# Building the gate-weighted diagonal matrices for the expert sums on the Vector engine instead of the Scalar engine

A Trainium2 kernel in raw Bass, reviewed for correctness before it was run.

## The reference

~~~python
import math
import jax, jax.numpy as jnp
from jax import lax
import numpy as np
D_MODEL = 1024
BATCH = 1
SEQ = 256
DEPTH = 2
N_MIXERS = 2
N_GLA_LAYERS = (DEPTH + 1) // 2
N_DIFF_LAYERS = DEPTH // 2
RMS_EPS = 1e-6
GLA_HEADS = 4
GLA_DK = D_MODEL // 2 // GLA_HEADS
GLA_DV = D_MODEL // GLA_HEADS
GLA_GATE_RANK = 16
GLA_TAU = 16.0
GLA_CHUNK = 64
GLA_QK = GLA_HEADS * GLA_DK
GLA_V = GLA_HEADS * GLA_DV
GLA_IN = 2 * GLA_QK + 2 * GLA_V + GLA_GATE_RANK
DIFF_HEADS = D_MODEL // 128
DIFF_DH = 64
DIFF_DV = 2 * DIFF_DH
DIFF_QK = 2 * DIFF_HEADS * DIFF_DH
DIFF_VW = DIFF_HEADS * DIFF_DV
DIFF_IN = 2 * DIFF_QK + DIFF_VW
ROPE_DIMS = DIFF_DH // 4
ROPE_THETA = 500000.0
Q_BLOCK = 128
PEER_HEADS = 8
PEER_NKEYS = 128
PEER_N_EXPERTS = PEER_NKEYS * PEER_NKEYS
PEER_DKEY = 128
PEER_TOPK = 16
PEER_TOKEN_BLOCK = 128
kernel_name = "hybrid_gla_diffattn_peer"
def rmsnorm(x, g):
    xf = x.astype(jnp.float32)
    y = xf * lax.rsqrt(jnp.mean(xf * xf, axis=-1, keepdims=True) + RMS_EPS)
    return (y * g.astype(jnp.float32)).astype(x.dtype)
def gla_mixer(h, w_in, w_gate_up, b_gate, g_norm, w_out):
    B, S, _ = h.shape
    nC = S // GLA_CHUNK
    proj = h @ w_in
    q, k, v, r, glr = jnp.split(
        proj, [GLA_QK, 2 * GLA_QK, 2 * GLA_QK + GLA_V, 2 * GLA_QK + 2 * GLA_V], axis=-1)
    glog = jax.nn.log_sigmoid((glr @ w_gate_up + b_gate).astype(jnp.float32)) / GLA_TAU
    def heads(t, d):
        return t.reshape(B, nC, GLA_CHUNK, GLA_HEADS, d).transpose(0, 3, 1, 2, 4)
    q = heads(q, GLA_DK) * (GLA_DK ** -0.5)
    k = heads(k, GLA_DK)
    v = heads(v, GLA_DV)
    cum = jnp.cumsum(heads(glog, GLA_DK), axis=3)
    last = cum[:, :, :, -1:, :]
    mid = cum[:, :, :, GLA_CHUNK // 2 - 1:GLA_CHUNK // 2, :]
    a = jnp.einsum('bhncd,bhnjd->bhncj', q * jnp.exp(cum - mid), k * jnp.exp(mid - cum))
    causal = jnp.tril(jnp.ones((GLA_CHUNK, GLA_CHUNK), dtype=bool))
    a = jnp.where(causal, a, 0.0)
    o_intra = jnp.einsum('bhncj,bhnjv->bhncv', a, v)
    kv = jnp.einsum('bhncd,bhncv->nbhdv', k * jnp.exp(last - cum), v)
    chunk_decay = jnp.exp(last[:, :, :, 0, :]).transpose(2, 0, 1, 3)
    def step(state, inp):
        dec, kv_c = inp
        return dec[..., None] * state + kv_c, state
    init = jnp.zeros((B, GLA_HEADS, GLA_DK, GLA_DV), kv.dtype)
    _, states = lax.scan(step, init, (chunk_decay, kv))
    o_inter = jnp.einsum('bhncd,nbhdv->bhncv', q * jnp.exp(cum), states)
    o = (o_intra + o_inter).transpose(0, 2, 3, 1, 4).reshape(B, S, GLA_HEADS, GLA_DV)
    o = rmsnorm(o, g_norm).reshape(B, S, GLA_V) * jax.nn.silu(r.astype(jnp.float32))
    return o.astype(h.dtype) @ w_out
def rope_partial(t, cos, sin):
    half = ROPE_DIMS // 2
    x1, x2, rest = t[..., :half], t[..., half:ROPE_DIMS], t[..., ROPE_DIMS:]
    return jnp.concatenate([x1 * cos - x2 * sin, x2 * cos + x1 * sin, rest], axis=-1).astype(t.dtype)
def diff_mixer(h, positions, w_in, lq1, lk1, lq2, lk2, g_norm, w_out, lambda_init):
    B, S, _ = h.shape
    nQ = S // Q_BLOCK
    proj = h @ w_in
    q, k, v = jnp.split(proj, [DIFF_QK, 2 * DIFF_QK], axis=-1)
    q = q.reshape(B, S, 2 * DIFF_HEADS, DIFF_DH)
    k = k.reshape(B, S, 2 * DIFF_HEADS, DIFF_DH)
    v = v.reshape(B, S, DIFF_HEADS, DIFF_DV)
    inv_freq = ROPE_THETA ** (-jnp.arange(0, ROPE_DIMS, 2, dtype=jnp.float32) / ROPE_DIMS)
    ang = positions.astype(jnp.float32)[..., None] * inv_freq
    cos, sin = jnp.cos(ang)[:, :, None, :], jnp.sin(ang)[:, :, None, :]
    q = rope_partial(q, cos, sin) * (DIFF_DH ** -0.5)
    k = rope_partial(k, cos, sin)
    q = q.reshape(B, S, DIFF_HEADS, 2, DIFF_DH)
    k = k.reshape(B, S, DIFF_HEADS, 2, DIFF_DH)
    lam = (jnp.exp(jnp.sum(lq1.astype(jnp.float32) * lk1.astype(jnp.float32)))
           - jnp.exp(jnp.sum(lq2.astype(jnp.float32) * lk2.astype(jnp.float32)))
           + lambda_init)
    qb = q.reshape(B, nQ, Q_BLOCK, DIFF_HEADS, 2, DIFF_DH).transpose(1, 0, 2, 3, 4, 5)
    key_idx = jnp.arange(S)
    def block(args):
        q_blk, i = args
        s = jnp.einsum('bqhmd,bkhmd->bhmqk', q_blk, k).astype(jnp.float32)
        q_idx = i * Q_BLOCK + jnp.arange(Q_BLOCK)
        mask = key_idx[None, :] <= q_idx[:, None]
        p = jax.nn.softmax(jnp.where(mask, s, -jnp.inf), axis=-1)
        attn = p[:, :, 0] - lam * p[:, :, 1]
        return jnp.einsum('bhqk,bkhv->bqhv', attn.astype(v.dtype), v)
    o = lax.map(block, (qb, jnp.arange(nQ)))
    o = o.transpose(1, 0, 2, 3, 4).reshape(B, S, DIFF_HEADS, DIFF_DV)
    o = rmsnorm(o, g_norm) * (1.0 - lambda_init)
    return o.reshape(B, S, DIFF_VW) @ w_out
def peer(h, w_query, sub_keys, expert_u, expert_v):
    B, S, D = h.shape
    tokens = h.reshape(-1, PEER_TOKEN_BLOCK, D)
    def block(x_blk):
        T = x_blk.shape[0]
        qry = (x_blk @ w_query).reshape(T, PEER_HEADS, 2, PEER_DKEY)
        scores = jnp.einsum('thpd,hpnd->thpn', qry, sub_keys).astype(jnp.float32)
        top_s, top_i = lax.top_k(scores, PEER_TOPK)
        cand_s = top_s[:, :, 0, :, None] + top_s[:, :, 1, None, :]
        cand_i = top_i[:, :, 0, :, None] * PEER_NKEYS + top_i[:, :, 1, None, :]
        cand_s = cand_s.reshape(T, PEER_HEADS, PEER_TOPK * PEER_TOPK)
        cand_i = cand_i.reshape(T, PEER_HEADS, PEER_TOPK * PEER_TOPK)
        best_s, best_pos = lax.top_k(cand_s, PEER_TOPK)
        idx = jnp.take_along_axis(cand_i, best_pos, axis=-1)
        gate = jax.nn.softmax(best_s, axis=-1)
        u = expert_u[idx]
        act = jax.nn.gelu(jnp.einsum('thkd,td->thk', u, x_blk), approximate=False)
        vsel = expert_v[idx]
        return jnp.einsum('thk,thkd->td', (gate * act).astype(vsel.dtype), vsel)
    return lax.map(block, tokens).reshape(B, S, D)
def setup_inputs(seed: int = 0) -> dict:
    key = jax.random.key(seed)
    ks = jax.random.split(key, 24)
    f32 = jnp.float32
    D = D_MODEL
    def nrm(k, shape, scale):
        return jax.random.normal(k, shape, f32) * scale
    x = jax.random.normal(ks[0], (BATCH, SEQ, D), f32)
    positions = jnp.broadcast_to(jnp.arange(SEQ, dtype=jnp.int32)[None, :], (BATCH, SEQ))
    return {
        "x": x,
        "positions": positions,
        "norm_mix": 1.0 + nrm(ks[1], (DEPTH, D), 0.02),
        "norm_ffn": 1.0 + nrm(ks[2], (DEPTH, D), 0.02),
        "norm_final": 1.0 + nrm(ks[3], (D,), 0.02),
        "gla_w_in": nrm(ks[4], (N_GLA_LAYERS, D, GLA_IN), D ** -0.5),
        "gla_w_gate_up": nrm(ks[5], (N_GLA_LAYERS, GLA_GATE_RANK, GLA_QK), GLA_GATE_RANK ** -0.5),
        "gla_b_gate": nrm(ks[6], (N_GLA_LAYERS, GLA_QK), 0.1),
        "gla_norm": 1.0 + nrm(ks[7], (N_GLA_LAYERS, GLA_HEADS, GLA_DV), 0.02),
        "gla_w_out": nrm(ks[8], (N_GLA_LAYERS, GLA_V, D), GLA_V ** -0.5),
        "diff_w_in": nrm(ks[9], (N_DIFF_LAYERS, D, DIFF_IN), D ** -0.5),
        "diff_lambda_q1": nrm(ks[10], (N_DIFF_LAYERS, DIFF_DH), 0.1),
        "diff_lambda_k1": nrm(ks[11], (N_DIFF_LAYERS, DIFF_DH), 0.1),
        "diff_lambda_q2": nrm(ks[12], (N_DIFF_LAYERS, DIFF_DH), 0.1),
        "diff_lambda_k2": nrm(ks[13], (N_DIFF_LAYERS, DIFF_DH), 0.1),
        "diff_norm": 1.0 + nrm(ks[14], (N_DIFF_LAYERS, DIFF_HEADS, DIFF_DV), 0.02),
        "diff_w_out": nrm(ks[15], (N_DIFF_LAYERS, DIFF_VW, D), DIFF_VW ** -0.5),
        "peer_w_query": nrm(ks[16], (DEPTH, D, PEER_HEADS * 2 * PEER_DKEY), D ** -0.5),
        "peer_sub_keys": nrm(ks[17], (DEPTH, PEER_HEADS, 2, PEER_NKEYS, PEER_DKEY), PEER_DKEY ** -0.5),
        "peer_u": nrm(ks[18], (DEPTH, PEER_N_EXPERTS, D), D ** -0.5),
        "peer_v": nrm(ks[19], (DEPTH, PEER_N_EXPERTS, D), PEER_HEADS ** -0.5),
    }
def reference(x, positions, norm_mix, norm_ffn, norm_final,
              gla_w_in, gla_w_gate_up, gla_b_gate, gla_norm, gla_w_out,
              diff_w_in, diff_lambda_q1, diff_lambda_k1, diff_lambda_q2, diff_lambda_k2,
              diff_norm, diff_w_out,
              peer_w_query, peer_sub_keys, peer_u, peer_v):
    h = x
    for i in range(DEPTH):
        hn = rmsnorm(h, norm_mix[i])
        j = i // N_MIXERS
        if i % N_MIXERS == 0:
            mix = gla_mixer(hn, gla_w_in[j], gla_w_gate_up[j], gla_b_gate[j],
                            gla_norm[j], gla_w_out[j])
        else:
            lambda_init = 0.8 - 0.6 * math.exp(-0.3 * i)
            mix = diff_mixer(hn, positions, diff_w_in[j], diff_lambda_q1[j], diff_lambda_k1[j],
                             diff_lambda_q2[j], diff_lambda_k2[j], diff_norm[j], diff_w_out[j],
                             lambda_init)
        h = h + mix.astype(h.dtype)
        ff = peer(rmsnorm(h, norm_ffn[i]), peer_w_query[i], peer_sub_keys[i], peer_u[i], peer_v[i])
        h = h + ff.astype(h.dtype)
    return rmsnorm(h, norm_final)
_drawn_inputs = setup_inputs
def setup_inputs(seed=0):
    import zlib
    import numpy as np
    out = dict(_drawn_inputs(seed))
    spreads = {}
    factors = {'norm_final': 3.006, 'diff_lambda_q1': 6.422, 'diff_norm': 3.406}
    for name, (base, spread) in spreads.items():
        noise = np.random.default_rng([zlib.crc32(name.encode()), seed]).standard_normal(out[name].shape)
        drawn = base * np.exp(spread * noise) if base else spread * noise
        out[name] = __import__('jax').numpy.asarray(drawn.astype(out[name].dtype))
    for name, factor in factors.items():
        out[name] = (out[name] * factor).astype(out[name].dtype)
    return out
~~~

## The kernel before

This version passed the check below.

Parts that the change does not touch are left out, as marked.

~~~python
import math
from contextlib import ExitStack
import numpy as np
import concourse.bass as bass
from concourse import mybir
P = 128
D = 1024
KD = D // P
SEQ = 256
NT = SEQ // P
EPS = 1e-6
NEG = -3.0e38
BANK = 512
GH, GDK, GDV, GCH, GRANK, GTAU = 4, 128, 256, 64, 16, 16.0
NCH = SEQ // GCH
DH, DDH, DDV = 8, 64, 128
ROPE, THETA = 16, 500000.0
PH, NK, TOPK = 8, 128, 16
HP = 2 * PH
SLOTS = PH * TOPK
PICKS = NT * SLOTS
NEXP = NK * NK
DIAGS = 8
LIST = 2 * TOPK
LISTS = SLOTS // LIST
TILES = 2 * NT
ROWS = TILES * SLOTS
FILL_NS = 1000
START = (0, 128, 256, 384)
BASE = (134, 262)
FINAL = 414
LANDED = 4
AHEAD = 7
TICKS = ROWS + LANDED + 4
IN_T, IN_STEP, TURN = 5, 0.65, 1.5
HEAD = 2
IN_END = [IN_T + KD * IN_STEP * (b + 1) + (TURN if b > 3 else 0) for b in range(6)]
ATT_T = IN_END[5] + TURN
NORM_O = ATT_T + DH * HEAD + 2
OUT_T = NORM_O + 3
OUT_END = [OUT_T + 1 + KD * IN_STEP * (b + 1) for b in range(2)]
FFN_T = OUT_END[1] + 1
Q_T, Q_STEP = FFN_T + 4.5, 0.16
Q_END = [Q_T + 4 * KD * Q_STEP * (b + 1) for b in range(4)]
SEARCH_T, PAIR_T = Q_END[0] + 3, 16
SEARCH = [0, 6, 28, 50, 66, 84, 100, 112] + [t + SEARCH_T + PAIR_T * b for t in BASE for b in range(LISTS)]
SEARCH[10], SEARCH[11] = BASE[1] + 2, BASE[1] + IN_END[1] + 2
GATE_LAG, SETTLE_FIRST = 4, 8
ADD_T, HN2_T = (8, 10), 12
QUERY_T, QUERY_TICKS = {2: 10, 3: 22, 4: 38, 5: 56, 6: 74, 7: 90}, 14
TURN2_T = 16
ANGLES_T = 112
UNITS = (("q", 0), ("q", 1), ("k", 0), ("k", 1), ("v", 0), ("v", 1), ("r", 0), ("r", 1), ("v", 2), ("out", 0),
# ... lines 54 to 68 left out
GROUPS = groups()
SUM_T = [first + size + LANDED + j for first, size in GROUPS for j in range(size)]
WBLK = KD * 512
A_Q, A_K, A_V, A_R, A_HX, A_KEYT = 24576, 25600, 26624, 28672, 28672, 30720
A_WQ = 8192
A_AT, A_ST, A_KN = (2560, 0), (3072, 512, 1536), 4096
A_QRY, A_SC = 2560, (3072, 3584, 0, 512)
A_HN, A_CAND, A_EQ = 26624, 28672, 29184
A_TS, A_TI, A_TIF, A_BS, A_BP, A_PAF, A_IJ, A_SM, A_GG = 24576, 24832, 25088, 25344, 25472, 25600, 25856, 26112, 26128
A_PA = A_TI
A_HALF = (0, 2048, 16384, 18432)
A_GAIN, A_RT, A_DV, A_KT, A_KEYT1, A_FINAL = 22528, 23552, 26624, 28672, 30720, 30720
ROW = 2 * D
EARLY = ("raw0", "raw1", 6144, 4096, "work0", "work1", "work2", "work3")
LATE = (8192, 10240, 12288, 14336, 20480, "raw0", "raw1", 6144, 4096)
def homes():
    home, turn, before, last, used = [], [], [], {}, {}
    for n in range(ROWS):
        at = EARLY[n % len(EARLY)] if n < SLOTS else LATE[(n - SLOTS) % len(LATE)]
        home.append(at)
        turn.append(used.get(at, 0))
# ... lines 90 to 92 left out
HOME, TURNS, BEFORE = homes()
def trunk_kernel(nc, x, positions, norm_mix, norm_ffn, norm_final,
# ... lines 95 to 99 left out
    ALU, ACT, AX = mybir.AluOpType, mybir.ActivationFunctionType, mybir.AxisListType
    ctx = ExitStack()
    with ctx:
        def sb(name, shape, dt=f32):
            return ctx.enter_context(nc.sbuf_tensor(name, shape, dt))
        sems = {}
        def S(name):
            if name not in sems:
                sems[name] = ctx.enter_context(nc.semaphore(name))
# ... lines 109 to 112 left out
        raw = sb("raw", [P, 4, D])
        ident = sb("ident", [P, P])
        iota = sb("iota", [P, TOPK])
        causalT = sb("causalT", [P, P])
# ... lines 117 to 127 left out
        bank_all = ctx.enter_context(nc.psum_tensor("banks", [P, 8 * BANK], f32))
# ... lines 129 to 134 left out
        G_MIX, G_GLA, G_DIFF, G_BG, N_GAINS = 0, 16, 24, 32, 36
        ST_SS, ST_V, ST_Y, ST_T, ST_DEC = 0, 8, 16, 24, 32
        words = hnT[:].rearrange("p m k t -> p (m k t)")
        dots, acts, weights, places = (words[:, k * PICKS:(k + 1) * PICKS] for k in range(4))
        diags = g_e3
        def x1(unit, off=0, n=D):
            return work[:, unit * D + off:unit * D + off + n]
        X_HX, X_T, X_Q, X_K, X_QT, X_S, X_P, X_TMP = range(8)
        X_ATT, X_O, X_SQ, X_QRY, X_SC, X_CAND, X_EQ = X_HX, X_Q, X_K, X_Q, X_QT, X_P, X_HX
# ... lines 144 to 165 left out
        def _(sp):
# ... lines 167 to 186 left out
            sp.dma_start(ar(A_GAIN, D), norm_ffn[1].rearrange("(a n) -> a n", a=1).broadcast_to([P, D])
                         ).then_inc(S("gffn1_loaded"), 16)
            def load_halves(m, first, w, blocks):
                for j in range(2 * blocks):
                    n = 24 * m + first + j
                    if n == 0:
                        sp.wait_ge(S("listed"), NT * LISTS)
# ... lines 194 to 211 left out
        def _(pool):
            pool.memset(ident[:], 0.0).then_inc(S("const0"), 1)
            pool.wait_ge(S("const0"), 1)
            pool.affine_select(out=ident[:], in_=ident[:], compare_op=ALU.not_equal, fill=1.0,
                               base=0, pattern=[[-1, P]], channel_multiplier=1
                               ).then_inc(S("ident_ready"), 1)
# ... lines 218 to 243 left out
            for n in range(ROWS):
                if n % LIST == 0:
                    pool.wait_ge(S("listed"), n // LIST + 1)
                if n == 3:
                    pool.wait_ge(S("kv_done"), 3)
# ... lines 249 to 252 left out
                if BEFORE[n] >= 0:
                    pool.wait_ge(S("v_used"), BEFORE[n] + 1)
                o = n % PICKS
                pool.indirect_dma_start(
                    pair(n), None, table,
# ... lines 258 to 260 left out
        def _(pe):
            pe.wait_ge(S("ident_ready"), 1)
            pe.wait_ge(S("small_loaded"), 16 * 5)
            nc.tensor.transpose(bank(7)[:, 0:N_GAINS], gain_rows[:], ident[0:N_GAINS, 0:N_GAINS]
                                ).then_inc(S("gains_transposed"), 1)
            def hx_transposes():
                for m, b in ((0, 0), (0, 1), (1, 0), (0, 2), (1, 1), (0, 3), (1, 2), (1, 3)):
                    if b == 0:
                        pe.wait_ge(S(f"hx{m}_ready"), 1)
                    for k in (2 * b, 2 * b + 1):
                        last = nc.tensor.transpose(
                            bank_all[:, k * SEQ + m * P:k * SEQ + (m + 1) * P],
                            ar(A_HX + m * D + k * P, P), ident[:])
                    if m:
                        last.then_inc(S("hx_transposed"), 1)
# ... lines 276 to 293 left out
            def turned_heads(kind, n, beside=None):
                blk = "qk".index(kind)
                if n == 0 and blk:
                    pe.wait_ge(S(f"win_loaded{blk}"), 16)
                dst = unit(kind, n)
                for j in range(2):
                    for k in range(KD):
                        if n == 0 and blk == 0 and j == 0 and k % 4 == 0:
                            pe.wait_ge(S("win_bottom_loaded" if k else "win_top_loaded"), 16)
                        w = ar(blk * WBLK + k * 512 + (2 * n + j) * P, P)
                        last = nc.tensor.matmul(dst[:, j * SEQ:(j + 1) * SEQ].rearrange("p (m t) -> p m t", m=NT), w,
                                                hnT[:, :, k, :], start=(k == 0), stop=(k == KD - 1))
                    if j == 0 and beside:
                        beside()
                last.then_inc(S(f"{kind}_done"), 1)
# ... lines 309 to 329 left out
            def gla_scores():
                pe.wait_ge(S("klT_ready"), 1)
                for m in range(NT):
                    for hh in range(GH):
                        last = nc.tensor.transpose(bank(2 + m)[:, hh * P:(hh + 1) * P],
                                                   g_e4[:, hh * SEQ + m * P:hh * SEQ + (m + 1) * P], ident[:])
                last.then_inc(S("kn_transposed"), 1)
                for m in range(NT):
# ... lines 338 to 357 left out
            def gla_out(m):
# ... lines 359 to 363 left out
                for hh in range(GH):
# ... lines 365 to 367 left out
                    for n in parts:
                        r0 = GCH * (n % 2)
                        last = nc.tensor.matmul(
# ... lines 371 to 373 left out
                            skip_group_check=True)
                last.then_inc(S("gla_o_done"), 1)
            def o_transposes(m):
                if m:
# ... lines 378 to 380 left out
                for k in range(KD):
                    if k % 4 == 0:
                        pe.wait_ge(S("o_ready"), 2 * m + k // 4 + 1)
                    last = nc.tensor.transpose(bank_all[:, k * P:(k + 1) * P], ar(A_R + m * D + k * P, P), ident[:])
                    if k % 4 == 3:
                        last.then_inc(S("o_transposed"), 1)
            def hn2_transposes(m):
                for k in range(KD):
                    if k % 4 == 0:
                        pe.wait_ge(S("hn2_ready"), 2 * m + k // 4 + 1)
                    last = nc.tensor.transpose(bank_all[:, 2 * BANK + k * P:2 * BANK + (k + 1) * P],
                                               hrows[:, m, k * P:(k + 1) * P], ident[:])
                    if k % 4 == 3:
                        last.then_inc(S("hn2_transposed"), 1)
            def query(m, b, beside=None):
# ... lines 396 to 399 left out
                for g in range(4):
# ... lines 401 to 405 left out
                    if g == 3:
                        last.then_inc(S("query_done"), 1)
                    if g == 0 and beside:
                        beside()
            def scores(m, b):
# ... lines 411 to 419 left out
            def expert_sum(n):
                tile = n // SLOTS
                if n % SLOTS == 0 and tile >= NT:
                    pe.wait_ge(S("h_updated"), 2 * (tile - NT + 1))
                pe.wait_ge(S("diag_ready"), n + 1)
                wait_landed(pe, n)
                for half in range(2):
                    last = nc.tensor.matmul(bank(2 * (tile % NT) + half),
                                            diags[:, n % DIAGS * P:(n % DIAGS + 1) * P],
                                            v_row(n)[:, half * 512:(half + 1) * 512],
                                            start=(n % SLOTS == 0), stop=(n % SLOTS == SLOTS - 1))
                last.then_inc(S("v_used"), 1)
            summed = 0
            def at(t):
                nonlocal summed
                while summed < ROWS and SUM_T[summed] < int(t):
                    expert_sum(summed)
                    summed += 1
            halves = 0
            def block1(t, dst):
                nonlocal halves
                for k in range(KD):
                    at(t + IN_STEP * (k + 1))
# ... lines 443 to 450 left out
            def turn(src, b, done):
                for k in range(KD):
                    last = nc.tensor.transpose(bank_all[:, b * BANK + k * P:b * BANK + (k + 1) * P],
                                               src[:, k * P:(k + 1) * P], ident[:])
                last.then_inc(S(done), 1)
            def diff(m, t):
# ... lines 457 to 468 left out
                def attn_transposes(n):
# ... lines 470 to 472 left out
                    for kt in range(m + 1):
                        last = nc.tensor.transpose(bank(2 * m + n % 2)[:, kt * P:(kt + 1) * P],
                                                   x1(X_ATT, n % 2 * 256 + kt * P, P), ident[:])
                    last.then_inc(S("attn_transposed"), 1)
                def outputs(n):
# ... lines 478 to 484 left out
                    last.then_inc(S("diff_o_done"), 1)
                first = m * DH
                for k in range(DH + 2):
                    at(t + HEAD * k)
                    if k < DH:
                        scores(first + k)
                    if k >= 2:
                        outputs(first + k - 2)
                    at(t + HEAD * k + 1)
                    if 1 <= k <= DH:
                        attn_transposes(first + k - 1)
            def layer1(m):
                t = BASE[m]
# ... lines 498 to 543 left out
            def query1(m, b, t):
                nonlocal halves
                for j in range(2):
                    pe.wait_ge(S(f"half_loaded{(halves + j) % 4}"), 16 * ((halves + j) // 4 + 1))
                for g in range(4):
                    for k in range(KD):
                        at(t + Q_STEP * (KD * g + k + 1))
                        w = A_HALF[(halves + k // (KD // 2)) % 4] + k % (KD // 2) * 512 + g * P
                        last = nc.tensor.matmul(bank(4 + b)[:, g * P:(g + 1) * P], ar(w, P), x1(X_T, k * P, P),
                                                start=(k == 0), stop=(k == KD - 1))
                    if g == 0 and b:
                        scores1(m, b - 1)
                last.then_inc(S("half_used"), 2)
# ... lines 557 to 597 left out
        def _(act):
            A = nc.scalar.activation
# ... lines 600 to 611 left out
            def hx_rows():
# ... lines 613 to 616 left out
                act.wait_ge(S("gains_transposed"), 1)
                A(gains[:], bank(7)[:, 0:N_GAINS], ACT.Copy).then_inc(S("gains_ready"), 1)
                root(1, NT)
                act.wait_ge(S("scale_ready"), 1)
                A(ar(A_HX + D, D), h[:, 1, :], ACT.Copy, scale=stat[:, ST_Y + 1:ST_Y + 2]).then_inc(S("hx1_ready"), 1)
            def hx_turned():
                act.wait_ge(S("gains_ready"), 1)
                for k in (0, 1, 4, 5):
                    act.wait_ge(S("hx_transposed"), k // 2 + 1)
                    A(hnT[:, :, k, :], bank_all[:, k * SEQ:(k + 1) * SEQ].rearrange("p (m t) -> p m t", m=NT), ACT.Copy,
                      scale=gains[:, G_MIX + k:G_MIX + k + 1]).then_inc(S("hnT_act"), 1)
            def gate_low_out():
                act.wait_ge(S("gate_inner_done"), 1)
                A(gate_low, bank(4)[0:GRANK, 0:SEQ], ACT.Copy).then_inc(S("gate_low_ready"), 1)
            def unit_out(kind, n, dst, function=ACT.Copy, scale=1.0):
                act.wait_ge(S(f"{kind}_done"), n + 1)
                A(dst, bank(unit_bank(kind, n)), function, scale=scale).then_inc(S(f"{kind}_out"), 1)
            def q_out(n):
                unit_out("q", n, ar(A_Q + n * 512, 512), scale=GDK ** -0.5)
            def k_out(n):
                unit_out("k", n, ar(A_K + n * 512, 512))
# ... lines 638 to 654 left out
            def gla_exp():
                act.wait_ge(S("act_chain"), 1)
                A(g_t, g_t, ACT.Exp, scale=-1.0).then_inc(S("act_chain"), 1)
            def gla_ln():
                act.wait_ge(S("act_chain"), 2)
                A(g_t, g_t, ACT.Ln, bias=1.0).then_inc(S("ln_ready"), 1)
            def gla_exps():
                act.wait_ge(S("x1_ready"), 1)
                A(g_e1, g_x, ACT.Exp, scale=1 / GTAU).then_inc(S("exps_ready"), 1)
                act.wait_ge(S("exps_ready"), 1)
                A(g_e2, g_x, ACT.Exp, scale=-1 / GTAU).then_inc(S("exps_ready"), 1)
                A(g_e3[:], g_cum, ACT.Exp, scale=1 / GTAU).then_inc(S("exps_ready"), 1)
                last_cum = g_cum.rearrange("p (g c) -> p g c", c=GCH)[:, :, GCH - 1]
                A(stat[:, ST_DEC:ST_DEC + GH * NCH], last_cum, ACT.Exp, scale=1 / GTAU).then_inc(S("exps_ready"), 1)
                act.wait_ge(S("x2_ready"), 1)
                A(g_e4, g_t, ACT.Exp, scale=1 / GTAU).then_inc(S("exps_ready"), 1)
            def gla_keys():
                act.wait_ge(S("kn_transposed"), 1)
                A(ar(A_KN, 1024), bank(2, 2), ACT.Copy).then_inc(S("kn_ready"), 1)
            def squared(m):
                return ar(A_HN + D, D) if m else raw[:, 0, :]
            def o_squares(m):
                act.wait_ge(S("gla_o_done"), m + 1)
                for hh in range(GH):
                    last = A(squared(m)[:, hh * GDV:(hh + 1) * GDV],
                             bank_all[:, 2 * BANK + hh * GDV:2 * BANK + (hh + 1) * GDV], ACT.Square,
                             accum_out=stat[:, ST_SS + hh:ST_SS + hh + 1])
                last.then_inc(S("o_squares"), 1)
            def o_root(m):
                act.preload_act_table(ACT.Sqrt)
                root(2 + 2 * m, GH)
            def o_turned(m, ks):
                for k in ks:
                    act.wait_ge(S("o_transposed"), 2 * m + k // 4 + 1)
                    A(hnT[:, m, k, :], bank_all[:, k * P:(k + 1) * P], ACT.Copy,
                      scale=gains[:, G_GLA + k:G_GLA + k + 1]).then_inc(S(("oT_low", "oT_high")[k // 4]), 1)
            def squares2(m):
                act.wait_ge(S("out_out"), 2 * m + 2)
                A(squared(m), h[:, m, :], ACT.Square, accum_out=stat[:, ST_SS:ST_SS + 1]
                  ).then_inc(S("squares_summed"), 1)
                root(3 + 2 * m, 1)
            def hn2_turned(m, half):
                act.wait_ge(S("hn2_transposed"), 2 * m + half + 1)
                A(ar(A_HN + m * D + half * 512, 512), bank(2 + half), ACT.Copy).then_inc(S("hn2T_ready"), 1)
            def sincos():
                act.wait_ge(S("angles_ready"), 1)
                A(ar(A_RT, 64), ar(A_RT, 64), ACT.Sin).then_inc(S("sincos_ready"), 1)
            def lam_exps():
                act.wait_ge(S("lam_dots"), 1)
                A(stat[:, 50:52], stat[:, 48:50], ACT.Exp).then_inc(S("lam_exps"), 1)
            def gate_exps(n):
                act.wait_ge(S("gate_args"), n + 1)
                gg = ar(A_GG + n * LIST % PICKS, LIST)
                A(gg, gg, ACT.Exp).then_inc(S("gate_exps"), 1)
                act.preload_act_table(ACT.Gelu)
            ticks = acted = raised = 0
            def expert_weights(g):
                first, size = GROUPS[g]
                o = first % PICKS
                act.wait_ge(S("u_dotted"), first + size)
                A(acts[:, o:o + size], dots[:, o:o + size], ACT.Gelu).then_inc(S("gelu_done"), 1)
                act.wait_ge(S("settled"), first // LIST + 1)
                act.wait_ge(S("gelu_done"), g + 1)
                for n in range(first, first + size):
                    o = n % PICKS
                    A(weights[:, o:o + 1], acts[:, o:o + 1], ACT.Copy, scale=ar(A_GG + o, 1)
                      ).then_inc(S("weighted"), 1)
                for n in range(first, first + size):
                    o = n % PICKS
                    if n == 0:
                        act.wait_ge(S("gla_o_done"), NT)
                    if n >= DIAGS:
                        act.wait_ge(S("v_used"), n - DIAGS + 1)
                    act.wait_ge(S("weighted"), n + 1)
                    A(diags[:, n % DIAGS * P:(n % DIAGS + 1) * P], ident[:], ACT.Copy, scale=weights[:, o:o + 1]
                      ).then_inc(S("diag_ready"), 1)
            def at(t):
                nonlocal ticks, acted, raised
                while ticks < int(t):
                    while raised < TILES * LISTS and needed_at(raised) <= ticks:
                        gate_exps(raised)
                        raised += 1
                    while acted < len(GROUPS) and sum(GROUPS[acted]) - 1 + LANDED <= ticks:
                        expert_weights(acted)
                        acted += 1
                    ticks += 1
            def evicted(dst, src, done, scale=1.0):
                A(dst, src, ACT.Copy, scale=scale).then_inc(S(done), 1)
            def gained1(turned, m, b, gain, done):
                act.wait_ge(S(turned), m + 1)
                for k in range(KD):
                    last = A(x1(X_T, k * P, P), bank_all[:, b * BANK + k * P:b * BANK + (k + 1) * P], ACT.Copy,
                             scale=gains[:, gain + k:gain + k + 1])
                last.then_inc(S(done), 1)
            def squares1(n, m):
                A(x1(X_HX), h[:, m, :], ACT.Square, accum_out=stat[:, ST_SS:ST_SS + 1]
                  ).then_inc(S("squares_summed"), 1)
                root(n, 1)
            def exps(n, m):
                w = (m + 1) * P
                act.wait_ge(S("max_ready"), n + 1)
                if n >= 2:
                    act.wait_ge(S("attn_ready"), n - 1)
                for half in range(2):
                    last = A(x1(X_P, n % 2 * 512 + half * 256, w), x1(X_S, n % 2 * 512 + half * 256, w), ACT.Exp,
                             bias=stat[:, 52 + (n % 2) * 2 + half:53 + (n % 2) * 2 + half],
                             accum_out=stat[:, 56 + (n % 2) * 2 + half:57 + (n % 2) * 2 + half])
                last.then_inc(S("exp_ready"), 1)
            def diff(m, t):
                w, first = (m + 1) * P, m * DH
                for k in range(DH + 1):
                    at(t + HEAD * k + 1)
                    if k < DH:
                        exps(first + k, m)
                    if k > 0:
                        n = first + k - 1
                        act.wait_ge(S("attn_transposed"), n + 1)
                        if k > 2:
                            act.wait_ge(S("diff_o_done"), n - 1)
                        evicted(x1(X_ATT, 512 + n % 2 * 256, w), bank(2 * m + n % 2)[:, 0:w], "attnT_ready")
                at(t + HEAD * DH + 2)
                act.wait_ge(S("diff_o_done"), first + DH)
                for hh in range(DH):
                    last = A(x1(X_SQ, hh * DDV, DDV), bank_all[:, 4 * BANK + hh * DDV:4 * BANK + (hh + 1) * DDV],
# ... lines 779 to 781 left out
            def layer1(m):
# ... lines 783 to 797 left out
                A(ar(A_KT, DH * SEQ).rearrange("p (h k) -> p h k", k=SEQ)[:, :, m * P:(m + 1) * P],
                  bank(6, 2).rearrange("p (h k) -> p h k", k=P), ACT.Copy).then_inc(S("k_T"), 1)
                diff(m, t + ATT_T)
                at(t + OUT_T)
# ... lines 802 to 815 left out
            def rows_copied():
                act.wait_ge(S("ffn1_rows"), NT)
                act.wait_ge(S("sc1_evicted"), 4 * NT)
                A(bank(6, 2), hrows[:, NT - 1, :], ACT.Copy).then_inc(S("rows_copied"), 1)
            hx_rows()
            hx_turned()
# ... lines 822 to 885 left out
        def _(dve):
            V = nc.vector
            chain = 0
            def link(ins):
                nonlocal chain
                chain += 1
                ins.then_inc(S("dve_chain"), 1)
# ... lines 893 to 905 left out
            def hx_rows():
                dve.wait_ge(S("x1_loaded"), 16)
                link(V.tensor_tensor_reduce(out=ar(A_HX + D, D), in0=h[:, 1, :], in1=h[:, 1, :], scale=1.0,
                                            scalar=0.0, op0=ALU.mult, op1=ALU.add,
                                            accum_out=stat[:, ST_SS + 1:ST_SS + 2]))
# ... lines 911 to 1034 left out
            def lam_dots():
                dve.wait_ge(S("lam_loaded"), 64)
                for s in range(2):
                    link(V.tensor_tensor_reduce(out=ar(A_RT + 512, DDH), in0=ar(A_RT + 256 + 128 * s, DDH),
                                                in1=ar(A_RT + 320 + 128 * s, DDH), scale=1.0, scalar=0.0,
                                                op0=ALU.mult, op1=ALU.add, accum_out=stat[:, 48 + s:49 + s]))
                V.memset(stat[:, 60:61], 0.0).then_inc(S("lam_dots"), 1)
# ... lines 1042 to 1057 left out
            def diff(m, t):
                w, first = (m + 1) * P, m * DH
                def mask_and_max(n):
                    bf = n % 2
# ... lines 1062 to 1074 left out
                def combined(n):
                    bf = n % 2
                    dve.wait_ge(S("exp_ready"), n + 1)
                    if n > first:
                        dve.wait_ge(S("attn_ready"), n)
                    link(V.reciprocal(stat[:, 62:64], stat[:, 56 + 2 * bf:58 + 2 * bf]))
# ... lines 1081 to 1088 left out
                for k in range(DH + 1):
                    at(t + HEAD * k)
                    if k > 0:
                        combined(first + k - 1)
                    at(t + HEAD * k + 1)
                    if k < DH:
                        mask_and_max(first + k)
                at(t + HEAD * DH + 3)
                dve.wait_ge(S("o1_squares"), m + 1)
# ... lines 1098 to 1103 left out
            def mix_rows(m):
                t = BASE[m]
                at(t)
                add_experts(m)
                at(t + 1)
                dve.wait_ge(S("squares_summed"), 4 + 2 * m)
                rsqrt(ST_SS, ST_V, ST_Y, ST_T, 1, D, 6 + 3 * m)
                V.tensor_scalar(x1(X_HX), h[:, m, :], stat[:, ST_Y:ST_Y + 1], None, ALU.mult
                                ).then_inc(S("mix_rows"), 1)
            def turned(m, s):
                at(BASE[m] + IN_END[2 * s + 1] + 1)
                dve.wait_ge(S("in1_evicted"), 6 * m + 2 * s + 2)
                rope((X_Q, X_K)[s], m)
            def attended(m):
                t = BASE[m]
                diff(m, t + ATT_T)
                for b in range(2):
                    at(t + OUT_END[b])
                    dve.wait_ge(S("half_used"), 24 * m + 14 + 2 * b)
                    hs = h[:, m, b * 512:(b + 1) * 512]
                    V.tensor_tensor(hs, hs, bank(4 + b), ALU.add).then_inc(S("out1_added"), 1)
                at(t + FFN_T + 1)
                dve.wait_ge(S("squares_summed"), 5 + 2 * m)
                rsqrt(ST_SS, ST_V, ST_Y, ST_T, 1, D, 8 + 3 * m)
                dve.wait_ge(S("gffn1_loaded"), 16)
                V.scalar_tensor_tensor(out=hrows[:, m, :], in0=h[:, m, :], scalar=stat[:, ST_Y:ST_Y + 1],
                                       in1=ar(A_GAIN, D), op0=ALU.mult, op1=ALU.mult
                                       ).then_inc(S("ffn1_rows"), 1)
            steps = 0
            def step(ins):
                nonlocal steps
                steps += 1
                ins.then_inc(S("search_step"), 1)
            def ordered():
                dve.wait_ge(S("search_step"), steps)
            def dot(n):
                wait_landed(dve, n)
                o = n % PICKS
                normed = hrows[:, o // SLOTS, :]
                if n >= ROWS - SLOTS:
                    dve.wait_ge(S("rows_copied"), 1)
                    normed = bank(6, 2)
                V.tensor_tensor_reduce(out=u_row(n), in0=u_row(n), in1=normed, scale=1.0,
                                       scalar=0.0, op0=ALU.mult, op1=ALU.add, accum_out=dots[:, o:o + 1]
                                       ).then_inc(S("u_dotted"), 1)
            ticks = settled = 0
            def at(t):
                nonlocal ticks, settled
                while ticks < int(t):
                    if 0 <= ticks - LANDED < ROWS:
                        dot(ticks - LANDED)
                    if ticks == ADD_T[0]:
                        add_out(1, 0)
                    if ticks == ADD_T[1]:
                        add_out(1, 1)
                    if ticks == HN2_T:
                        hn2_rows(1)
                    while settled < TILES * LISTS and max(needed_at(settled) + GATE_LAG, SETTLE_FIRST) <= ticks:
                        settle(settled)
                        settled += 1
                    ticks += 1
            def tops(off, half, b):
                return ar(off + b * 4 * TOPK, 4 * TOPK).rearrange("p (h q k) -> p h q k", h=2, q=2)[:, :, half, :]
            def search(tile, b):
                t = SEARCH[tile * LISTS + b]
                at(t)
                first = tile % NT * SLOTS + b * LIST
                spent = 0
                latest = START[tile] + b * LIST - AHEAD
                def used(ns):
                    nonlocal spent
                    spent += ns
                    at(min(t + spent / FILL_NS, latest))
                def two_rounds(n, ns, src, top, idx):
                    for r in range(2):
                        for kind in range(3 if r == 0 else 2):
                            for j in range(n):
                                if kind == 0:
                                    last = V.max(top(j, r), src(j))
                                elif kind == 1:
                                    last = V.max_index(idx(j, r), top(j, r), src(j))
                                else:
                                    last = V.match_replace(src(j), top(j, r), src(j), NEG)
                                if j == n - 1:
                                    step(last)
                            used(n * ns)
                            ordered()
                if tile < NT:
                    dve.wait_ge(S("scores_out"), tile * LISTS + b + 1)
                    sc, cand, e = scores_of(b), ar(A_CAND, 2 * 256), ar(A_EQ, 2 * 256)
                else:
                    dve.wait_ge(S("sc1_evicted"), tile * LISTS - 7 + b)
                    sc, cand, e = x1(X_SC, 4 * b * NK, 4 * NK), x1(X_CAND, 0, 2 * 256), x1(X_CAND, 512, 2 * 256)
                ts, ti, tif = (o + b * 4 * TOPK for o in (A_TS, A_TI, A_TIF))
                two_rounds(4, 260, lambda j: sc[:, j * NK:(j + 1) * NK],
                           lambda j, r: ar(ts + j * TOPK + 8 * r, 8),
                           lambda j, r: ar(ti + j * TOPK + 8 * r, 8).bitcast(u32))
# ... lines 1201 to 1205 left out
                ordered()
                bs, bp, gg = A_BS + b * LIST, A_BP + b * LIST, A_GG + first
                two_rounds(2, 410, lambda j: cand[:, j * 256:(j + 1) * 256],
                           lambda j, r: ar(bs + j * TOPK + 8 * r, 8),
                           lambda j, r: ar(bp + j * TOPK + 8 * r, 8).bitcast(u32))
                b3 = ar(bs, LIST).rearrange("p (g k) -> p g k", k=TOPK)
                g3 = ar(gg, LIST).rearrange("p (g k) -> p g k", k=TOPK)
                V.tensor_tensor(g3, b3, b3[:, :, 0:1].broadcast_to([P, 2, TOPK]), ALU.subtract
                                ).then_inc(S("gate_args"), 1)
                pa, paf, ij = A_PA + b * 4 * TOPK, A_PAF + b * 2 * LIST, A_IJ + b * 2 * LIST
                pu = ar(bp, LIST).bitcast(u32)
                V.tensor_scalar(ar(pa, LIST).bitcast(u32), pu, 4, None, ALU.logical_shift_right)
                step(V.tensor_scalar(ar(pa + LIST, LIST).bitcast(u32), pu, 15, None, ALU.bitwise_and))
                used(600)
                ordered()
                step(V.tensor_copy(ar(paf, 2 * LIST), ar(pa, 2 * LIST).bitcast(u32)))
                e3 = e.rearrange("p (s k) -> p s k", k=TOPK)
                e4 = e.rearrange("p (h s k) -> p h s k", h=2, s=TOPK)
                for half in range(2):
                    ordered()
                    step(V.tensor_tensor(e3, ar(paf + half * LIST, LIST).unsqueeze(2).broadcast_to([P, LIST, TOPK]),
                                         iota[:].unsqueeze(1).broadcast_to([P, LIST, TOPK]), ALU.is_equal))
                    used(600)
                    ordered()
# ... lines 1230 to 1232 left out
                    ordered()
                    step(V.tensor_reduce(ar(ij + half * LIST, LIST), e3, AX.X, ALU.add))
                    used(600)
                ordered()
                step(V.tensor_scalar(ar(ij, LIST), ar(ij, LIST), float(NK), float(tile // NT * NEXP), ALU.mult, ALU.add))
                ordered()
                V.tensor_tensor(places[:, first:first + LIST].bitcast(i32), ar(ij, LIST), ar(ij + LIST, LIST),
                                ALU.add).then_inc(S("listed"), 1)
            def settle(n):
                g3 = ar(A_GG + n * LIST % PICKS, LIST).rearrange("p (g k) -> p g k", k=TOPK)
                sm = A_SM
                dve.wait_ge(S("gate_exps"), n + 1)
# ... lines 1245 to 1248 left out
                V.tensor_tensor(g3, g3, ar(sm + 2, 2).unsqueeze(2).broadcast_to([P, 2, TOPK]), ALU.mult
                                ).then_inc(S("settled"), 1)
            def add_experts(tile):
                m = tile % NT
                dve.wait_ge(S("v_used"), (tile + 1) * SLOTS)
                for half in range(2):
                    hs = h[:, m, half * 512:(half + 1) * 512]
# ... lines 1256 to 1313 left out
_INS = ["x", "positions", "norm_mix", "norm_ffn", "norm_final",
# ... lines 1315 to 1317 left out
_OUTS = [((1, SEQ, D), "float32")]
def kernel(**inputs):
# ... lines 1320 to 1327 left out
    for name in _INS:
        a = _np.ascontiguousarray(inputs[name])
        arrays[f"in_{name}_dram"] = a
        args.append(nc.dram_tensor(f"in_{name}_dram", a.shape, _mybir.dt.from_np(a.dtype), kind="ExternalInput").ap())
    for i, (shape, dtype) in enumerate(_OUTS):
        dt = _mybir.dt.from_np(_np.dtype(dtype))
        args.append(nc.dram_tensor(f"out_{i}_dram", shape, dt, kind="ExternalOutput").ap())
# ... lines 1335 to 1338 left out
~~~

## The change

The Scalar engine used to turn each Gelu activation into a gated weight with one instruction, then scale the identity by it with a second. The change leaves only the batched Gelu on that engine. A new `diagonals(g)` on the Vector engine multiplies `ident` by the activation and the gate in a single two-scalar `tensor_scalar`. It runs one tick after the group's Gelu, so the Scalar engine is relieved and the intermediate `weights` column and its `weighted` semaphore are no longer needed.

~~~diff
--- before.py
+++ after.py
@@ -712,23 +712,8 @@
                 first, size = GROUPS[g]
                 o = first % PICKS
                 act.wait_ge(S("u_dotted"), first + size)
                 A(acts[:, o:o + size], dots[:, o:o + size], ACT.Gelu).then_inc(S("gelu_done"), 1)
-                act.wait_ge(S("settled"), first // LIST + 1)
-                act.wait_ge(S("gelu_done"), g + 1)
-                for n in range(first, first + size):
-                    o = n % PICKS
-                    A(weights[:, o:o + 1], acts[:, o:o + 1], ACT.Copy, scale=ar(A_GG + o, 1)
-                      ).then_inc(S("weighted"), 1)
-                for n in range(first, first + size):
-                    o = n % PICKS
-                    if n == 0:
-                        act.wait_ge(S("gla_o_done"), NT)
-                    if n >= DIAGS:
-                        act.wait_ge(S("v_used"), n - DIAGS + 1)
-                    act.wait_ge(S("weighted"), n + 1)
-                    A(diags[:, n % DIAGS * P:(n % DIAGS + 1) * P], ident[:], ACT.Copy, scale=weights[:, o:o + 1]
-                      ).then_inc(S("diag_ready"), 1)
             def at(t):
                 nonlocal ticks, acted, raised
                 while ticks < int(t):
                     while raised < TILES * LISTS and needed_at(raised) <= ticks:
@@ -1145,14 +1130,30 @@
                     normed = bank(6, 2)
                 V.tensor_tensor_reduce(out=u_row(n), in0=u_row(n), in1=normed, scale=1.0,
                                        scalar=0.0, op0=ALU.mult, op1=ALU.add, accum_out=dots[:, o:o + 1]
                                        ).then_inc(S("u_dotted"), 1)
-            ticks = settled = 0
+            def diagonals(g):
+                first, size = GROUPS[g]
+                dve.wait_ge(S("gelu_done"), g + 1)
+                for n in range(first, first + size):
+                    o = n % PICKS
+                    if n == 0:
+                        dve.wait_ge(S("gla_o_done"), NT)
+                    if n % LIST == 0:
+                        dve.wait_ge(S("settled"), n // LIST + 1)
+                    if n >= DIAGS:
+                        dve.wait_ge(S("v_used"), n - DIAGS + 1)
+                    V.tensor_scalar(diags[:, n % DIAGS * P:(n % DIAGS + 1) * P], ident[:], acts[:, o:o + 1],
+                                    ar(A_GG + o, 1), ALU.mult, ALU.mult).then_inc(S("diag_ready"), 1)
+            ticks = settled = weighed = 0
             def at(t):
-                nonlocal ticks, settled
+                nonlocal ticks, settled, weighed
                 while ticks < int(t):
                     if 0 <= ticks - LANDED < ROWS:
                         dot(ticks - LANDED)
+                    if weighed < len(GROUPS) and sum(GROUPS[weighed]) + LANDED <= ticks:
+                        diagonals(weighed)
+                        weighed += 1
                     if ticks == ADD_T[0]:
                         add_out(1, 0)
                     if ticks == ADD_T[1]:
                         add_out(1, 1)
~~~

## The check

The check is the build for the chip, then a run in the instruction-level simulator with its race detector on. The run must end, and the outputs must be finite and agree with the reference within bounds. The ways it can end:

A. it passes
B. a data race: two accesses to the same memory (SBUF, PSUM or DRAM) that nothing orders, a PSUM bank conflict among them
C. a semaphore race: a wait that different increments can meet, or an increment or clear that is not ordered with a wait and can change what the wait sees
D. deadlock or hang: instructions wait on each other for ever, whether the build finds the cycle, the simulator stops, or the run times out
E. NaN or inf turns up in an output or on the way
F. wrong values: finite, but they differ from the reference by more than the check allows
G. a read of memory that was never written or still holds another tile's data, or an access out of bounds
H. the build refuses the kernel: no space, an operand or instruction that the hardware rules do not allow, or a check of the builder such as low-precision accumulation
I. the chip stops the program with an error

## The review, before the run

**Values.** The old result was `ident * (acts * gate)`; the new one is `(ident * acts) * gate`. Off-diagonal entries stay zero and diagonal entries agree. Both pointer scalars are [P, 1] at one dtype, as the Trainium skill ("DVE: scalar operands, raw-bit mode, write accounting and state across instructions") requires. The operand order matches the existing `tensor_scalar(..., float(NK), float(...), ALU.mult, ALU.add)`.

**`diags`.** DVE writes slot `n % 8` after `dve.wait_ge(S("v_used"), n - DIAGS + 1)`. PE reads it after `pe.wait_ge(S("diag_ready"), n + 1)`. There is one increment per row, from one engine, in order. The alias with `g_e3` is covered at n = 0 by `gla_o_done >= NT`, and later rows follow in DVE order. PE waited for `ident_ready`, so the same wait also orders the Pool writes of `ident`.

**`acts`.** Gelu writes it and DVE waits `gelu_done >= g + 1`, one increment per group. The overwrite 256 rows later waits for `u_dotted`, which later DVE instructions raise, so the old read is ordered before it.

**`dots`.** The Scalar engine reads it before `gelu_done`, which DVE now observes. The rewrite 256 rows later is safe.

**Gates at `A_GG`.** `settle` and `diagonals` now share DVE, and the read after write is guarded by `dve.wait_ge(S("settled"), n // LIST + 1)`. Waiting only at `n % LIST == 0` is enough for data, since later rows of the list follow in the same stream.

**Semaphore counts.** No shown code still waits on `weighted`. The last diagonals fall at tick 512 + 4 = 516, below `TICKS` = 520. For tile 0 they fall at 132, before `add_experts(0)` at 134.

**Cross-engine order.** DVE tick T needs Gelus from Scalar tick T − 1, so there is one tick of slack where the DMA buffers used to give several. In the attention loop `exps` and `mask_and_max` meet at the same position, and every Gelu needed has been issued. With groups of four, `v_used` of row n − 8 belongs to a tick well before the diagonals.

**Least trusted place: the self-wait on `settled` in the first list.** DVE runs in order, so the `settle(0)` that raises `settled` must be issued before `diagonals(0)` waits for it.
- `settle(0)` is issued when `max(needed_at(settled) + GATE_LAG, SETTLE_FIRST) <= ticks`, so never before tick 8.
- `diagonals(0)` is issued at the first tick with `sum(GROUPS[0]) + LANDED <= ticks`, which is size + 4.
- Inside one tick the code runs `dot`, then `diagonals`, then `add_out`, and `settle` last.

With a first group of four rows, both land on tick 8. `diagonals(0)` comes first and blocks on `settled >= 1`, while the only instruction that could raise it stands behind it in the same queue. A smaller first group reaches the wait even earlier. Only a first group of five or more rows escapes.

The old code tolerated this order because the Scalar engine did the waiting and DVE could go on to tick 8.

`groups()` is not shown, but several numbers suggest four. `TICKS` allows exactly four ticks after `LANDED`. `DIAGS` is two groups of four. The nine `LATE` buffers leave 9 + 4 − 4 − 4 − 1 = 4 ticks for a landing, equal to `LANDED`. No shown line sets a larger first group, and `SETTLE_FIRST` was not lowered. Later lists look safe if `needed_at(n)` is near `n * LIST`: `settle` at 32n + 4 precedes diagonals at 32n + size + 4.

A secondary doubt is the Scalar engine's position when it runs `squares2(1)`. That function waits for `out_out`, apparently raised by DVE's `add_out` at tick 10. If it is placed before Scalar tick 7, it would now form a cycle as well.

Chances: A 0.39, B 0.04, C 0.01, D 0.51, E 0.01, F 0.02, G 0.01, H 0.01, I 0.00.

Forecast: D

## The result

The version deadlocked.

~~~text
DeadlockException: Deadlock detected!
simulate(): machine quiescent with 26 timeline(s) still parked — deadlock:
  core 0 I-10927: parked on DeviceAcquire { device: Engine { engine: Activation, component: WAIT_STAGE }, role: OTHER, parts: DeviceParts { mask: 65535, mode: 0 } }
  core 0 I-10928: parked on DeviceAcquire { device: Engine { engine: Activation, component: WAIT_STAGE }, role: OTHER, parts: DeviceParts { mask: 65535, mode: 0 } }
  core 0 I-10981: parked on DeviceAcquire { device: Engine { engine: DVE, component: WAIT_STAGE }, role: OTHER, parts: DeviceParts { mask: 65535, mode: 0 } }
  core 0 I-233: parked on SemWait { wait: SyncWait { sync_type: semaphore, id: 150, ant_name: Some("v_used"), wait_mode: sem_ge_imm, wait_value: Some(1), wait_reg: None }, receive_overhead_ns: 8 }
  core 0 I-2691: parked on SemWait { wait: SyncWait { sync_type: semaphore, id: 188, ant_name: Some("diag_ready"), wait_mode: sem_ge_imm, wait_value: Some(1), wait_reg: None }, receive_overhead_ns: 12 }
  core 0 I-5857: parked on SemWait { wait: SyncWait { sync_type: semaphore, id: 227, ant_name: Some("u_dotted"), wait_mode: sem_ge_imm, wait_value: Some(4), wait_reg: None }, receive_overhead_ns: 8 }
  core 0 I-5859: parked on DeviceAcquire { device: Engine { engine: Activation, component: WAIT_STAGE }, role: OTHER, parts: DeviceParts { mask: 65535, mode: 0 } }
  core 0 I-5861: parked on DeviceAcquire { device: Engine { engine: Activation, component: WAIT_STAGE }, role: OTHER, parts: DeviceParts { mask: 65535, mode: 0 } }
  core 0 I-5863: parked on DeviceAcquire { device: Engine { engine: Activation, component: WAIT_STAGE }, role: OTHER, parts: DeviceParts { mask: 65535, mode: 0 } }
  core 0 I-5865: parked on DeviceAcquire { device: Engine { engine: Activation, component: WAIT_STAGE }, role: OTHER, parts: DeviceParts { mask: 65535, mode: 0 } }
  core 0 I-5867: parked on DeviceAcquire { device: Engine { engine: Activation, component: WAIT_STAGE }, role: OTHER, parts: DeviceParts { mask: 65535, mode: 0 } }
  core 0 I-5869: parked on DeviceAcquire { device: Engine { engine: Activation, component: WAIT_STAGE }, role: OTHER, parts: DeviceParts { mask: 65535, mode: 0 } }
  core 0 I-6920: parked on SemWait { wait: SyncWait { sync_type: semaphore, id: 241, ant_name: Some("settled"), wait_mode: sem_ge_imm, wait_value: Some(1), wait_reg: None }, receive_overhead_ns: 7 }
  core 0 I-6921: parked on DeviceAcquire { device: Engine { engine: DVE, component: WAIT_STAGE }, role: OTHER, parts: DeviceParts { mask: 65535, mode: 0 } }
[cut]
~~~

## The repair

A later version passed the same check. Against the failing version:

~~~diff
--- before.py
+++ after.py
@@ -1144,30 +1144,30 @@
                         dve.wait_ge(S("v_used"), n - DIAGS + 1)
                     V.tensor_scalar(diags[:, n % DIAGS * P:(n % DIAGS + 1) * P], ident[:], acts[:, o:o + 1],
                                     ar(A_GG + o, 1), ALU.mult, ALU.mult).then_inc(S("diag_ready"), 1)
             ticks = settled = weighed = 0
             def at(t):
                 nonlocal ticks, settled, weighed
                 while ticks < int(t):
                     if 0 <= ticks - LANDED < ROWS:
                         dot(ticks - LANDED)
-                    if weighed < len(GROUPS) and sum(GROUPS[weighed]) + LANDED <= ticks:
-                        diagonals(weighed)
-                        weighed += 1
                     if ticks == ADD_T[0]:
                         add_out(1, 0)
                     if ticks == ADD_T[1]:
                         add_out(1, 1)
                     if ticks == HN2_T:
                         hn2_rows(1)
                     while settled < TILES * LISTS and max(needed_at(settled) + GATE_LAG, SETTLE_FIRST) <= ticks:
                         settle(settled)
                         settled += 1
+                    while weighed < len(GROUPS) and max(sum(GROUPS[weighed]) + LANDED, SETTLE_FIRST) <= ticks:
+                        diagonals(weighed)
+                        weighed += 1
                     ticks += 1
             def tops(off, half, b):
                 return ar(off + b * 4 * TOPK, 4 * TOPK).rearrange("p (h q k) -> p h q k", h=2, q=2)[:, :, half, :]
             def search(tile, b):
                 t = SEARCH[tile * LISTS + b]
                 at(t)
                 first = tile % NT * SLOTS + b * LIST
                 spent = 0
                 latest = START[tile] + b * LIST - AHEAD
~~~

## Which parts matter

Each of these was run through the same check:

- only the part of the repair at lines 1153 to 1155 (from `if weighed < len(GROUPS) and sum(GROUPS[weighed]) + LANDED <= ticks:`) of the failing version: deadlocked, as before
- only the part of the repair at lines 1165 to 1165 (from `ticks += 1`) of the failing version: deadlocked, as before

## Why

The fault is a wait that the Vector engine makes on itself. The change moved the wait on `settled` from the Scalar engine's `expert_weights` into the Vector engine's `diagonals`: `dve.wait_ge(S("settled"), n // LIST + 1)`. The instruction that raises `settled` also belongs to the Vector engine: the last one in `settle`, with `.then_inc(S("settled"), 1)`.

Both are issued from the Vector engine's `at`, so code order decides.
- `diagonals(0)` is issued at the first tick where `sum(GROUPS[weighed]) + LANDED <= ticks`, which is tick s + 4 for a first group of s rows.
- `settle(0)` needs `max(needed_at(settled) + GATE_LAG, SETTLE_FIRST) <= ticks`, so it is issued at tick 8 at the earliest. Within a tick it stands after `diagonals`.

For any s up to 4 the wait therefore comes first and its increment stands behind it in the same stream.

`groups()` is left out, but the message bounds s. The wait on `settled` with value 1 is reached only at n = 0, in `diagonals(0)`, after the wait `gelu_done >= 1` has passed. So the Gelu of group 0 has run. The parked wait on `u_dotted` with value 4 matches `act.wait_ge(S("u_dotted"), first + size)` of a later group. By tick s + 4 the Vector engine has issued dots for rows 0 to s, which is s + 1 increments. That is below 4 only if s is 1 or 2, so `diagonals(0)` was issued at tick 5 or 6, before `settle(0)` could be.

The other parked waits follow from this one.
- The Vector engine stops at `settled >= 1`, so no `diag_ready` is raised. The Tensor engine stops in `expert_sum(0)` at `pe.wait_ge(S("diag_ready"), n + 1)`, value 1.
- No `v_used` is raised. The wait on it with value 1 fits the Pool line `pool.wait_ge(S("v_used"), BEFORE[n] + 1)` where `BEFORE[n]` is 0.
- The remaining dots stand behind the blocked wait, so the Scalar engine stays at `u_dotted >= 4`.

The earlier kernel survived because the Scalar engine waited for `settled`, while the Vector engine went on to tick 8 and issued `settle(0)`.

The repair moves the block and changes its condition, and both parts of the diff are needed. Removing the old block alone leaves `diagonals` with no caller, so `diag_ready` is never raised. Adding the new block alone leaves the old `if` in front, which still issues `diagonals(0)` at tick s + 4. Both parts deadlocked.

In the new block two things act together. The `max(..., SETTLE_FIRST)` keeps `diagonals(0)` back until tick 8, and its place after the `settle` loop puts the increment in front of the wait in that tick. By the count above, either one alone would fail: the move alone still issues at tick 5 or 6, and the delay alone still issues before `settle(0)` at tick 8 (both not run). That the repair passes also implies that `needed_at(0)` is at most 4.

This cures the cycle: the increment now precedes the wait in the same queue. The change from `if` to `while` lets the groups held back until tick 8 go out together. Whether `if` would also pass there is not run.

The evidence does not give the exact first group size, nor `needed_at` for later lists.

## On a chip

The chip would hang too. The Trainium skill ("PSUM — Partial Sum Buffer") states that the VectorE queue is strictly first in, first out, so an instruction behind the blocked wait can never raise `settled`. By "Debugging Trainium Hangs" such an unsatisfiable wait ends in an execution timeout; no chip run is shown.

## The review in hindsight

The forecast was right and so was the cause. The deciding step was to notice that waiter and raiser of `settled` now share one in-order engine, and to compare size + 4 with `SETTLE_FIRST` = 8 together with the order inside the tick: `dot`, `diagonals`, `add_out`, `settle`.

One inference was wrong. "several numbers suggest four" took the first group to have four rows. The parked `u_dotted` wait with value 4, beside a passed `gelu_done` wait, shows one or two. The argument did not depend on it, because the review also said "A smaller first group reaches the wait even earlier."

Giving 0.39 to a pass left much weight on a first group of five or more rows, for which the review had found no supporting line. The secondary doubt about `squares2(1)` did not bind: the printed tool text, cut as it is, shows no wait on `out_out`, and the repaired version passes without a change to that function.

## What to carry to other kernels

When work moves from one engine to another, list every semaphore it waits on and find which engine raises it. If the new engine raises it itself, the raising instruction must be issued earlier in that engine's own stream. Where ticks or schedules generate the order, compute both issue ticks for the first trip, floors such as `SETTLE_FIRST` included, and then check the order inside a shared tick. A delay without the right place, or the right place without the delay, can leave the cycle intact.
